# Two-layer attention trunk with sliding-window, latent and differential heads

A Trainium2 kernel in Tile, and a series of changes to it. Each change is traced through the code, then its result is given.

Each of the two layers streams its weights through `wraw` and `wsp`, splits them into high and low float32r parts, and accumulates three-term products in the four `psg` banks with `sweep`. The attention work is written as Python generators which `Lanes` keeps in a first-in first-out queue and runs on two lanes, one generator per lane; `sweep` steps the lanes between weight tiles, so lane matmuls fall between the projection matmuls. PE instructions keep the order in which the code issues them, while Tile schedules the other engines and sets every semaphore. Tags such as `p0`, `p1`, `pT0`, `qE0` and the PSUM tags `b0` and `b1` mostly belong to one lane, and `gy`, `k`, `v`, `rot`, `raw` and `et` are shared. The delays a generator yields decide when its next step is issued; conditions such as `tabled[0]`, `turned[g]` and `lanes.finish` decide what must have been issued first.

## The inputs

The reference program's inputs, by name, type and shape:

~~~text
x: float32 [1, 512, 2048]
positions: int32 [1, 512]
pre_norm_w: float32 [2, 2048]
post_norm_w: float32 [2, 2048]
w_in: float32 [2, 2048, 5952]
diff_lambda_q1: float32 [2, 64]
diff_lambda_k1: float32 [2, 64]
diff_lambda_q2: float32 [2, 64]
diff_lambda_k2: float32 [2, 64]
diff_subln_w: float32 [2, 128]
sink_logits: float32 [2, 16]
mla_q_norm_w: float32 [2, 512]
mla_kv_norm_w: float32 [2, 512]
w_uq: float32 [2, 512, 768]
w_ukv: float32 [2, 512, 1024]
w_out: float32 [2, 2048, 2048]
~~~

## The kernel

This version passes the check below.

~~~python
import math
from collections import deque
from contextlib import ExitStack, nullcontext
import numpy as np
import concourse.bass as bass
import concourse.tile as tile
from concourse import mybir
from concourse.masks import make_identity
from concourse._compat import with_exitstack
F32 = mybir.dt.float32
F32R = mybir.dt.float32r
I32 = mybir.dt.int32
AF = mybir.ActivationFunctionType
ALU = mybir.AluOpType
AX = mybir.AxisListType
P = 128
S = 512
NB = S // P
DM = 2048
KT = DM // P
DEPTH = 2
NEG = -1e30
EPS = 1e-6
SUB_EPS = 1e-5
MAGIC = 12582912.0
RSQRT_SEED = 0x5F3759DF
A_Q, A_K, A_V, A_G = 0, 512, 1024, 1536
B_Q, B_K, B_G = 2048, 3072, 3328
C_Q, C_KV, C_KR, C_G = 4352, 4864, 5376, 5440
_NAMES = ["x", "positions", "pre_norm_w", "post_norm_w", "w_in", "diff_lambda_q1",
          "diff_lambda_k1", "diff_lambda_q2", "diff_lambda_k2", "diff_subln_w", "sink_logits",
          "mla_q_norm_w", "mla_kv_norm_w", "w_uq", "w_ukv", "w_out"]
def two_pi_pieces():
    from fractions import Fraction
    two_pi = Fraction("6.28318530717958647692528676655900576839433879875021")
    out, rest = [], two_pi
    for gran in (10, 23, 36):
        part = Fraction(int(rest * 2 ** gran), 2 ** gran)
        out.append(float(part))
        rest -= part
    out.append(float(rest))
    return out
class Lanes:
    def __init__(self):
        self.now = 0.0
        self.queue = deque()
        self.lane = [None, None]
    def add(self, fn, *args):
        task = {"make": lambda lane: fn(lane, *args), "ready": 0.0, "until": None, "done": False}
        self.queue.append(task)
        return task
    def step(self, i, draw=True):
        if self.lane[i] is None:
            if not self.queue or not draw:
                return False
            task = self.queue.popleft()
            task["gen"] = task["make"](i)
            self.lane[i] = task
        task = self.lane[i]
        if task["ready"] > self.now or (task["until"] is not None and not task["until"]()):
            return False
        task["until"] = None
        try:
            got = next(task["gen"])
        except StopIteration:
            task["done"] = True
            self.lane[i] = None
            return True
        if callable(got):
            task["until"] = got
        else:
            task["ready"] = self.now + got
        return True
    def tick(self):
        for i in range(2):
            self.step(i)
    def finish_until(self, cond, draw=lambda: True):
        while not cond():
            if not (self.step(0, draw()) | self.step(1, draw())):
                ready = [t["ready"] for t in self.lane if t is not None and t["ready"] > self.now]
                assert ready, "a lane waits for something that is issued later"
                self.now = min(ready)
    def finish(self, *tasks):
        self.finish_until(lambda: all(t["done"] for t in tasks),
                          lambda: any(t is q for t in tasks for q in self.queue))
@with_exitstack
def trunk(ctx: ExitStack, tc: tile.TileContext, ins, inv_freq, out):
    nc = tc.nc
    PS = bass.MemoryType.PSUM
    const = ctx.enter_context(tc.tile_pool(name="const", bufs=1))
    w2 = ctx.enter_context(tc.tile_pool(name="w2", bufs=1))
    wraw = ctx.enter_context(tc.tile_pool(name="wraw", bufs=N_RAW))
    wsp = ctx.enter_context(tc.tile_pool(name="wsp", bufs=N_SPLIT))
    small = ctx.enter_context(tc.tile_pool(name="small", bufs=8))
    layer_c = ctx.enter_context(tc.tile_pool(name="layer_c", bufs=1))
    psg = ctx.enter_context(tc.tile_pool(name="psg", bufs=4, space=PS))
    psa = ctx.enter_context(tc.tile_pool(name="psa", bufs=2, space=PS))
    dram = ctx.enter_context(tc.tile_pool(name="dram", bufs=1, space=bass.MemoryType.DRAM))
    def slot(name, tag, dt=F32, shape=(P, S)):
        return w2.tile(list(shape), dt, name=name, tag=tag, bufs=SLOTS[tag])
    def bank(name, lane):
        return psa.tile([P, S], F32, name=name, tag=f"b{lane}")
    def sm(name, n=4, dt=F32):
        return small.tile([P, n], dt, name=name, tag=f"sm{n}")
    lanes = Lanes()
    V = nc.vector
    A = nc.scalar
    def late(ins, pin=True):
        if pin:
            tc.keep_in_program_order(ins)
    def mm(out_, a, b, start, stop):
        lanes.now += max(0.107, 0.417e-3 * math.prod(b.shape[1:]))
        nc.tensor.matmul(out_, a, b, start=start, stop=stop, skip_group_check=True)
    def transpose(out_, in_):
        lanes.now += 0.107
        nc.tensor.transpose(out_, in_, ident)
    def split(hi, lo, src, scale=None, behind=False, E=V):
        if scale is None:
            late(A.copy(hi, src), behind)
            E.tensor_tensor(lo, src, hi.bitcast(F32), op=ALU.subtract)
        else:
            late(A.activation(hi, src, AF.Copy, scale=scale), behind)
            E.scalar_tensor_tensor(lo, src, scale, hi.bitcast(F32), op0=ALU.mult, op1=ALU.subtract)
    def rsqrt(x, name, n=4):
        y, u = sm(name, n), sm("rsq_u", n)
        V.tensor_scalar(u.bitcast(I32), x.bitcast(I32), 1, None, op0=ALU.arith_shift_right)
        V.tensor_scalar(y.bitcast(I32), u.bitcast(I32), -1, RSQRT_SEED, op0=ALU.mult, op1=ALU.add)
        for _ in range(3):
            V.tensor_tensor(u, y, y, op=ALU.mult)
            V.scalar_tensor_tensor(u, u, -0.5, x, op0=ALU.mult, op1=ALU.mult)
            V.scalar_tensor_tensor(y, u, 1.5, y, op0=ALU.add, op1=ALU.mult)
        return y
    ident = const.tile([P, P], F32, name="ident")
    make_identity(nc, ident)
    act_hi = const.tile([P, 2, KT, 256], F32R, name="act_hi")
    act_lo = const.tile([P, 2, KT, 256], F32R, name="act_lo")
    ones_r = const.tile([P, P], F32R, name="ones_r")
    ones_f = const.tile([P, 2], F32, name="ones_f")
    nc.gpsimd.memset(ones_f, 1.0)
    A.activation(ones_r, ident, AF.Copy, scale=0.0, bias=1.0)
    causal = const.tile([P, S], F32, name="causal")
    nc.gpsimd.memset(causal, 0.0)
    nc.gpsimd.affine_select(out=causal[:, 384:512], in_=causal[:, 384:512], pattern=[[-1, P]],
                            compare_op=ALU.is_ge, fill=NEG, base=0, channel_multiplier=1)
    band = const.tile([P, 256], F32, name="band")
    nc.gpsimd.memset(band, 0.0)
    nc.gpsimd.affine_select(out=band[:, 0:128], in_=band[:, 0:128], pattern=[[1, P]],
                            compare_op=ALU.is_gt, fill=NEG, base=0, channel_multiplier=-1)
    nc.gpsimd.affine_select(out=band[:, 128:256], in_=band[:, 128:256], pattern=[[-1, P]],
                            compare_op=ALU.is_ge, fill=NEG, base=0, channel_multiplier=1)
    x_mid = dram.tile([S, DM], F32, name="x_mid")
    y_spill = [dram.tile([P, 8, S], F32, name=f"y_spill{l}") for l in range(DEPTH)]
    tabs = [const.tile([P, NB, 64], F32, name=n) for n in ("cos", "sin")]
    pos_i = const.tile([P, NB], I32, name="pos_i")
    freq = slot("freq", "p1", shape=(P, 32))
    nc.gpsimd.dma_start(out=pos_i, in_=ins["positions"].rearrange("b (m p) -> p (b m)", p=P))
    nc.gpsimd.dma_start(out=freq, in_=inv_freq.partition_broadcast(P))
    tabled = [False]
    def rope_tables(lane):
        co, si = tabs
        pos = sm("pos", NB)
        V.tensor_copy(pos, pos_i)
        H = 32 * NB
        room = [slot("angles", "p0") for _ in range(2)]
        ang, r, t, *ks = (room[i // 4][:, H * (i % 4):H * (i % 4) + H] for i in range(6))
        for m in range(NB):
            V.tensor_scalar(ang[:, 32 * m:32 * m + 32], freq, pos[:, m:m + 1], None, op0=ALU.mult)
        pc = two_pi_pieces()
        V.tensor_copy(r, ang)
        for k, e in zip(ks, (22, 11, 0)):
            V.tensor_scalar(t, r, 1.0 / (2 * math.pi * 2.0 ** e), MAGIC, op0=ALU.mult, op1=ALU.add)
            V.tensor_scalar(k, t, -MAGIC, None, op0=ALU.add)
            if e:
                for j in range(3):
                    V.scalar_tensor_tensor(r, k, -pc[j] * 2.0 ** e, r, op0=ALU.mult, op1=ALU.add)
        V.tensor_copy(r, ang)
        for lev, j in ((0, 0), (1, 0), (0, 1), (2, 0), (1, 1), (0, 2), (2, 1), (1, 2), (0, 3), (2, 2)):
            V.scalar_tensor_tensor(r, ks[lev], -pc[j] * 2.0 ** (22, 11, 0)[lev], r,
                                   op0=ALU.mult, op1=ALU.add)
        V.tensor_scalar(t, r, 1.0 / (2 * math.pi), MAGIC, op0=ALU.mult, op1=ALU.add)
        V.tensor_scalar(t, t, -MAGIC, None, op0=ALU.add)
        for j in range(3):
            V.scalar_tensor_tensor(r, t, -pc[j], r, op0=ALU.mult, op1=ALU.add)
        lim = 3.1415925
        V.tensor_scalar(r, r, lim, -lim, op0=ALU.min, op1=ALU.max)
        V.tensor_scalar(t, r, -1.0, None, op0=ALU.mult)
        V.tensor_tensor(t, t, r, op=ALU.max)
        V.tensor_scalar(t, t, -1.0, math.pi / 2, op0=ALU.mult, op1=ALU.add)
        rv, tv = (z.rearrange("p (m f) -> p m f", f=32) for z in (r, t))
        yield L_TABLES
        late(A.activation(co[:, :, 0:32], tv, AF.Sin))
        late(A.activation(si[:, :, 32:64], rv, AF.Sin))
        V.tensor_copy(co[:, :, 32:64], co[:, :, 0:32])
        V.tensor_scalar(si[:, :, 0:32], si[:, :, 32:64], -1.0, None, op0=ALU.mult)
        tabled[0] = True
        yield 0.0
    def rope(dst, src, m, heads):
        co, si = tabs
        t = slot("rope", "et")[:, 0:heads * 64]
        sv, tv, dv = (x.rearrange("p (h d) -> p h d", d=64) for x in (src, t, dst))
        V.tensor_tensor(tv[:, :, 0:32], sv[:, :, 32:64],
                        si[:, m:m + 1, 0:32].broadcast_to([P, heads, 32]), op=ALU.mult)
        V.tensor_tensor(tv[:, :, 32:64], sv[:, :, 0:32],
                        si[:, m:m + 1, 32:64].broadcast_to([P, heads, 32]), op=ALU.mult)
        V.tensor_tensor(dv, sv, co[:, m:m + 1, :].broadcast_to([P, heads, 64]), op=ALU.mult)
        V.tensor_tensor(dst, dst, t, op=ALU.add)
    def rope_parts(src, heads=2):
        co, si = tabs
        t = slot("rope", "et")[:, 0:NB * heads * 64].rearrange("p (m c) -> p m c", m=NB)
        sv, tv = (z.rearrange("p m (h d) -> p m h d", d=64) for z in (src, t))
        def wide(table):
            d = table.shape[2]
            return table.rearrange("p m (o d) -> p m o d", o=1).broadcast_to([P, NB, heads, d])
        V.tensor_tensor(tv[:, :, :, 0:32], sv[:, :, :, 32:64], wide(si[:, :, 0:32]), op=ALU.mult)
        V.tensor_tensor(tv[:, :, :, 32:64], sv[:, :, :, 0:32], wide(si[:, :, 32:64]), op=ALU.mult)
        V.tensor_tensor(sv, sv, wide(co), op=ALU.mult)
        return t
    def doubled(dst, a, b, u):
        one, two = (z[:, :, 64 * u:64 * u + 64].rearrange("p m (o d) -> p m o d", o=1)
                    .broadcast_to([P, NB, 2, 64]) for z in (a, b))
        V.tensor_tensor(dst.rearrange("p m (o d) -> p m o d", o=2), one, two, op=ALU.add)
    ahead, behind, fine = [False], [True], [False]
    def stream(w, segs, nk, C, rows=0, before=None):
        for k0 in range(0, nk, 2):
            raw = wraw.tile([P, 2, S], F32, name="raw", tag="raw")
            c = 0
            for off, width in segs:
                nc.sync.dma_start(
                    out=raw[:, :, c:c + width],
                    in_=w[rows + k0 * P:rows + (k0 + 2) * P, off:off + width].rearrange("(k p) c -> p k c", p=P))
                c += width
            for i in range(2):
                if before:
                    before(rows // P + k0 + i)
                hi = wsp.tile([P, S], F32R, name="whi", tag="whi")[:, 0:C]
                lo = wsp.tile([P, S], F32R, name="wlo", tag="wlo")[:, 0:C]
                with (tc.high_priority() if ahead[0] else nullcontext()):
                    split(hi, lo, raw[:, i, 0:C], behind=behind[0], E=nc.gpsimd if ahead[0] or i else V)
                behind[0] = False
                yield k0 + i, hi, lo
    def three(out_ap, a, b, first, last):
        (ah, al), (bh, bl) = a, b
        mm(out_ap, ah, bh, start=first, stop=False)
        mm(out_ap, ah, bl, start=False, stop=False)
        mm(out_ap, al, bh, start=False, stop=last)
    def sweep(tiles, nk, jobs, after=None):
        def run(group):
            for job in jobs:
                for n, t in group:
                    job(t, n == 0, n == nk - 1)
                if fine[0] and job is not jobs[-1]:
                    lanes.tick()
            for n, t in group:
                if after:
                    after(n)
            lanes.tick()
        held = []
        for n, t in enumerate(tiles):
            held.append((n, t))
            if n in (0, nk - 2):
                continue
            run(held)
            held = []
    def act(k):
        return act_hi[:, :, k, :], act_lo[:, :, k, :]
    def act_block(k, m):
        c = slice((m % 2) * P, (m % 2) * P + P)
        return act_hi[:, m // 2, k, c], act_lo[:, m // 2, k, c]
    def cut(pair, j, n=P):
        return pair[0][:, j * n:(j + 1) * n], pair[1][:, j * n:(j + 1) * n]
    def gbanks(n):
        return [psg.tile([P, S], F32, name="g", tag="g") for _ in range(n)]
    def gemm_tok(block, w, segs, C, nk=KT, ms=range(NB), kruns=None, before=None):
        ps = gbanks(len(ms))
        def tiles():
            for k0, cnt in kruns or ((0, nk),):
                for k, hi, lo in stream(w, segs, cnt, C, k0 * P, before):
                    yield k0 + k, hi, lo
        sweep(tiles(), nk, [lambda t, a, z, p=p, m=m: three(p[:, 0:C], block(t[0], m), t[1:], a, z)
                            for p, m in zip(ps, ms)])
        return ps
    def gemm_T(rows, w, segs, nk=KT, after=None):
        ps = gbanks(4)
        sweep(stream(w, segs, nk, S), nk,
              [lambda t, a, z, p=p, j=j: three(p, cut(t[1:], j), rows(t[0]), a, z) for j, p in enumerate(ps)],
              after)
        return ps
    def silu(ps, rows, gate):
        t = slot("tanh", "et")
        V.tensor_tensor(gate, ps, rows, op=ALU.mult)
        A.activation(t, gate, AF.Tanh, scale=0.5)
        V.scalar_tensor_tensor(gate, t, 1.0, gate, op0=ALU.add, op1=ALU.mult)
    def stack_q(lane, tag, tok_tiles, c0):
        t = bank("qT", lane)
        for m in range(NB):
            transpose(t[:, m * P:(m + 1) * P], tok_tiles[m][:, c0:c0 + P])
        e, o = slot("qe", tag, F32R), slot("qo", tag, F32R)
        A.copy(e[0:64], t[0:64])
        A.copy(o[64:128], t[64:128])
        V.tensor_tensor(e[64:128], t[0:64], e[0:64].bitcast(F32), op=ALU.subtract)
        V.tensor_tensor(o[0:64], t[64:128], o[64:128].bitcast(F32), op=ALU.subtract)
        return e, o
    def dup_k(lane, tok_tiles, c0, tag="k"):
        t = bank("kT", lane)
        for m in range(NB):
            transpose(t[:, m * P:(m + 1) * P], tok_tiles[m][:, c0:c0 + P])
        hi, lo = slot("kh", tag, F32R), slot("kl", tag, F32R)
        split(hi, lo, t)
        return hi, lo
    def prob_slots(lane):
        a, b, d = (slot("p", f"p{lane}") for _ in range(3))
        return [a[:, 0:128], b[:, 0:256], a[:, 128:512], d]
    def causal_AV(lane, probs, v):
        def turn(js):
            t = bank("pT", lane)
            base = 0
            for j in js:
                for i in range(j, NB):
                    transpose(t[:, base + (i - j) * P:base + (i - j + 1) * P], probs[i][:, j * P:(j + 1) * P])
                base += (NB - j) * P
            hi, lo = slot("pTh", f"pT{lane}", F32R), slot("pTl", f"pT{lane}", F32R)
            split(hi[:, 0:base], lo[:, 0:base], t[:, 0:base])
            return hi, lo
        def use(js, pair):
            base = 0
            for j in js:
                n = (NB - j) * P
                c = slice(base, base + n)
                three(o[:, j * P:S], v(j), (pair[0][:, c], pair[1][:, c]), j == 0, j == 2)
                base += n
        last = turn((0,))
        yield L_SPLIT
        o = bank("oT", lane)
        for prev, js in (((0,), (1, 3)), ((1, 3), (2,))):
            use(prev, last)
            last = turn(js)
            yield L_SPLIT
        use((2,), last)
        return o
    def softmax_rows(p, scores, n, mask, scale, den=None):
        mx, nm, rec = (sm(z, 1) for z in ("mx", "nm", "rec"))
        given = den is not None
        den = den if given else sm("den", 1)
        V.tensor_tensor_reduce(p, scores, mask, 1.0, -3e38, op0=ALU.add, op1=ALU.max, accum_out=mx)
        V.tensor_scalar(nm, mx, scale, -1.0, op0=ALU.mult, op1=ALU.mult)
        A.activation(p, p, AF.Exp, bias=nm, scale=scale, accum_out=den)
        if given:
            return den
        V.reciprocal(rec, den)
        return rec
    def col_sums(t, sq):
        for m in range(NB):
            mm(t[:, 2 * m:2 * m + 2], sq[:, m * P:(m + 1) * P], ones_f, start=m == 0, stop=m == NB - 1)
        return t[:, 0:2 * NB].rearrange("p (m u) -> p m u", u=2)[:, :, 0]
    def diagonals(r, tag):
        rh, rl = sm("rh", NB, F32R), sm("rl", NB)
        V.tensor_copy(rh, r)
        V.tensor_tensor(rl, r, rh.bitcast(F32), op=ALU.subtract)
        dh, dl = slot("dh", tag, F32R), slot("dl", tag, F32R)
        eye = ident.rearrange("p (o k) -> p o k", o=1).broadcast_to([P, NB, P])
        for d, z in ((dh, rh.bitcast(F32)), (dl, rl)):
            V.tensor_tensor(d.rearrange("p (m k) -> p m k", k=P), eye,
                            z.rearrange("p (m o) -> p m o", o=1).broadcast_to([P, NB, P]), op=ALU.mult)
        return dh, dl
    def spread(t, diag):
        mm(t, ones_r, diag[0], start=True, stop=False)
        mm(t, ones_r, diag[1], start=False, stop=True)
    def column(name, l, n):
        t = layer_c.tile([P, n], F32, name=f"{name}{l}")
        if l == 0:
            nc.scalar.dma_start(out=t, in_=ins[name][l].rearrange("(k p) -> p k", p=P))
        else:
            late(nc.sync.dma_start(out=t, in_=ins[name][l].rearrange("(k p) -> p k", p=P)))
        return t
    def layer_constants(l):
        c = dict(qnw=column("mla_q_norm_w", l, 4), kvnw=column("mla_kv_norm_w", l, 4))
        lam_init = 0.8 - 0.6 * math.exp(-0.3 * l)
        sub = layer_c.tile([P, 1], F32, name=f"sub{l}")
        late(nc.sync.dma_start(out=sub, in_=ins["diff_subln_w"][l].rearrange("(p o) -> p o", o=1)))
        V.tensor_scalar(sub, sub, 0.5 * (1.0 - lam_init), None, op0=ALU.mult)
        sink = layer_c.tile([P, 16], F32, name=f"sink{l}")
        nsink = layer_c.tile([P, 16], F32, name=f"nsink{l}")
        late(nc.sync.dma_start(out=sink, in_=ins["sink_logits"][l].partition_broadcast(P)))
        V.tensor_scalar(nsink, sink, -1.0, None, op0=ALU.mult)
        lt = slot("lam_in", "et", shape=(P, 4, 64))
        for i, n in enumerate(("q1", "k1", "q2", "k2")):
            late(nc.sync.dma_start(out=lt[:, i, :], in_=ins["diff_lambda_" + n][l].partition_broadcast(P)))
        d, junk = sm("lam_d", 2), slot("lam_j", "et", shape=(P, 64))
        for i in range(2):
            V.tensor_tensor(junk, lt[:, 2 * i, :], lt[:, 2 * i + 1, :], op=ALU.mult)
            V.tensor_reduce(d[:, i:i + 1], junk, axis=AX.X, op=ALU.add)
        A.activation(d, d, AF.Exp)
        nlam = layer_c.tile([P, 1], F32, name=f"nlam{l}")
        V.tensor_tensor(nlam, d[:, 1:2], d[:, 0:1], op=ALU.subtract)
        V.tensor_scalar(nlam, nlam, -lam_init, None, op0=ALU.add)
        c.update(sub=sub, sink=sink, nsink=nsink, nlam=nlam)
        return c
    def row_scales(name, ssps):
        n = len(ssps)
        ss = sm(name + "_ss", n)
        for u, ssp in enumerate(ssps):
            V.tensor_reduce(ss[:, u:u + 1], ssp, axis=AX.X, op=ALU.add)
        V.tensor_scalar(ss, ss, 1.0 / DM, EPS, op0=ALU.mult, op1=ALU.add)
        return rsqrt(ss, name, n)
    def feed(half, xs, pre, r_in, there, first=False):
        done = [0, 0]
        def turn(lane, u):
            c = slice(u * P, u * P + P)
            for n in range(4):
                if there[0] <= n:
                    yield lambda: there[0] > n
                yield L_FEED if n == 0 else L_FEED2
                t = bank("hT", lane)
                for j in range(4):
                    transpose(t[:, j * P:(j + 1) * P], xs[n][u][:, j * P:(j + 1) * P])
                h = slot("h", f"pT{lane}").rearrange("p (k x) -> p k x", x=P)
                V.tensor_tensor(h, t.rearrange("p (k x) -> p k x", x=P),
                                pre[:, 4 * n:4 * n + 4].rearrange("p (k o) -> p k o", o=1).broadcast_to([P, 4, P]),
                                op=ALU.mult)
                split(act_hi[:, half, 4 * n:4 * n + 4, c], act_lo[:, half, 4 * n:4 * n + 4, c], h,
                      E=nc.gpsimd if first and u else V)
                done[u] += 1
            yield L_FEED2
        def scale(lane):
            yield L_SCALE
            ssps = [sm("ssp") for _ in range(2)]
            for n in range(4):
                for u in range(2):
                    sq = slot("sq", f"qE{lane}")
                    late(A.activation(sq, xs[n][u], AF.Square, accum_out=ssps[u][:, n:n + 1]), first)
                yield L_FEED2
            V.tensor_copy(r_in[:, 2 * half:2 * half + 2], row_scales("rin", ssps))
            yield 0.0
        return [lanes.add(turn, u) for u in range(2)], done, lanes.add(scale)
    def norm_rows(name, l, tag):
        rows = []
        for n in range(4):
            rows.append(slot(name, tag))
            nc.gpsimd.dma_start(out=rows[n], in_=ins[name][l, n * S:(n + 1) * S].partition_broadcast(P))
        return rows
    def layer(l, pre, norms, r_in, start=None):
        w_in, w_out, w_uq, w_ukv = (ins[n][l] for n in ("w_in", "w_out", "w_uq", "w_ukv"))
        gates = [None] * KT
        def gate_chunk(col, first, after=None):
            for j, ps in enumerate(gemm_T(act, w_in, [(col, S)], after=after)):
                gates[first + j] = slot("gate", "gy")
                silu(ps, r_rows, gates[first + j])
        kr, kb = [], []
        vb = [slot("vb", "v", F32R, (P, NB, P)) for _ in range(2)]
        def fed(half, k):
            if start and half == 0:
                start(k)
            tasks, done, _ = norms[half]
            lanes.finish_until(lambda: min(done) > k // 4,
                               lambda: any(t is q for t in tasks for q in lanes.queue))
        def keys(lane):
            yield L_KEYS
            if not tabled[0]:
                yield lambda: tabled[0]
            for g in range(2):
                split(vb[g][:, :, 0:64], vb[g][:, :, 64:128], kv_raw[:, :, 192 + 64 * g:256 + 64 * g])
            for c0, n in ((64, 2), (0, 1)):
                src = kv_raw[:, :, c0:c0 + 64 * n]
                t = rope_parts(src, n)
                kd = []
                for u in range(n):
                    kd.append(slot("kd", f"p{lane}").rearrange("p (m c) -> p m c", m=NB))
                    doubled(kd[u], src, t, u)
                yield L_ROPE
                for u in range(n):
                    pair = dup_k(lane, [kd[u][:, m] for m in range(NB)], 0, "k" if n == 2 else "kr")
                    (kb.append if n == 2 else kr.extend)(pair)
                    yield L_SPLIT
        def rotate_q(lane, g, m):
            yield L_TURN
            if not tabled[0]:
                yield lambda: tabled[0]
            rope(qt[g][m], qt[g][m], m, 8)
            yield L_TURN
            turned[g] += 1
        def queries(g, ps, ms):
            for t_ps, m in zip(ps, ms):
                qt[g][m] = slot("q_rot", "rot")
                A.activation(qt[g][m], t_ps, AF.Copy, scale=r_in[:, m:m + 1])
        turned = [0, 0]
        kv_raw = slot("kv_raw", "raw", shape=(P, NB, 320))
        qt = [[None] * NB for _ in range(2)]
        for half in range(2):
            ms = (2 * half, 2 * half + 1)
            ps = gemm_tok(act_block, w_in, [(C_KR, 64), (B_K, 256)], 320, ms=ms,
                          before=lambda k: fed(half, k))
            lanes.finish(norms[half][2])
            for t_ps, m in zip(ps, ms):
                A.activation(kv_raw[:, m, :], t_ps[:, 0:320], AF.Copy, scale=r_in[:, m:m + 1])
            if half == 0:
                c = layer_constants(l)
            queries(0, gemm_tok(act_block, w_in, [(B_Q, 512)], 512, ms=ms), ms)
        def sw_scores(lane, g, h, q):
            pt = [slot("p", f"p{lane}", shape=(P, 2, 256)) for _ in range(2)]
            mx, nm, es, den = (sm(z) for z in ("mx", "nm", "es", "den"))
            blocks = []
            for i0 in (0, 2):
                t = bank("sc", lane)
                for i in (i0, i0 + 1):
                    k0 = max(i - 1, 0) * P
                    c0, c1 = 256 * (i - i0) + (P if i == 0 else 0), 256 * (i - i0) + 256
                    cc = slice(i * P, (i + 1) * P)
                    mm(t[:, c0:c1], q[:, cc], kb[g][0][:, k0:(i + 1) * P], start=True, stop=False)
                    mm(t[:, c0:c1], q[:, cc], kb[g][1][:, k0:(i + 1) * P], start=False, stop=True)
                for i in (i0, i0 + 1):
                    b0 = P if i == 0 else 0
                    p = pt[i0 // 2][:, i - i0, b0:256]
                    V.tensor_tensor_reduce(p, t[:, 256 * (i - i0) + b0:256 * (i - i0) + 256], band[:, b0:256],
                                           1.0, -3e38, op0=ALU.add, op1=ALU.max, accum_out=mx[:, i:i + 1])
                    blocks.append(p)
            V.tensor_scalar(nm, mx, -(64.0 ** -0.5), c["nsink"][:, h:h + 1], op0=ALU.mult, op1=ALU.min)
            A.activation(es, nm, AF.Exp, bias=c["sink"][:, h:h + 1])
            for i in range(NB):
                A.activation(blocks[i], blocks[i], AF.Exp, bias=nm[:, i:i + 1], scale=64.0 ** -0.5,
                             accum_out=den[:, i:i + 1])
            V.tensor_tensor(den, den, es, op=ALU.add)
            V.reciprocal(den, den)
            for i in range(NB):
                V.tensor_scalar(blocks[i], blocks[i], den[:, i:i + 1], None, op0=ALU.mult)
            return pt
        def sw_pair(lane, g, pr):
            if turned[g] < NB or not kr:
                yield lambda: turned[g] == NB and kr
            qq = stack_q(lane, f"qE{lane}", qt[g], 128 * pr)
            yield L_SPLIT
            pts = []
            for u in range(2):
                pts.append(sw_scores(lane, g, 8 * g + 2 * pr + u, qq[u]))
                yield L_ROWS
            yield L_SW
            def turn(u, js):
                t = bank("pT", lane)
                base = 0
                for j in js:
                    for i in range(j, min(j + 2, NB)):
                        off = 128 if i == j else 0
                        transpose(t[:, base:base + P], pts[u][i // 2][:, i % 2, off:off + P])
                        base += P
                hi, lo = slot("pTh", f"pT{lane}", F32R), slot("pTl", f"pT{lane}", F32R)
                split(hi[:, 0:base], lo[:, 0:base], t[:, 0:base])
                return hi, lo
            def use(o, js, pair):
                base = 0
                for j in js:
                    n = (min(j + 2, NB) - j) * P
                    cc = slice(base, base + n)
                    for i in range(2):
                        mm(o[:, j * P:j * P + n], vb[g][:, j], pair[i][:, cc], start=j == 0 and i == 0,
                           stop=j == 3 and i == 1)
                    base += n
            k = 4 + 4 * g + pr
            for u in range(2):
                last = turn(u, (0, 2))
                yield L_SPLIT
                o = bank("oT", lane)
                use(o, (0, 2), last)
                last = turn(u, (1, 3))
                yield L_SPLIT
                use(o, (1, 3), last)
                rest = slot("rest", f"qE{lane}")
                A.copy(rest[0:64], o[64:128])
                if u == 0:
                    both = slot("both", f"qE{lane}")
                V.tensor_tensor(both[64 * u:64 * u + 64], o[0:64], rest[0:64], op=ALU.add)
            yield lambda: gates[k] is not None
            V.scalar_tensor_tensor(gates[k], both, 0.5, gates[k], op0=ALU.mult, op1=ALU.mult)
            nc.gpsimd.dma_start(out=y_spill[l][:, k - 4, :], in_=gates[k])
        ahead[0] = True
        r_rows = slot("r_rows", "Rin")
        r_sq = layer_c.tile([P, NB], F32, name=f"r_sq{l}")
        def spread_r(lane):
            V.tensor_tensor(r_sq, r_in, r_in, op=ALU.mult)
            d = diagonals(r_in, f"pT{lane}")
            yield L_SPLIT
            t = bank("R", lane)
            spread(t, d)
            A.copy(r_rows, t)
        lanes.add(spread_r)
        if start:
            lanes.add(rope_tables)
        lanes.add(keys)
        for m in range(NB):
            lanes.add(rotate_q, 0, m)
        pairs = [[lanes.add(sw_pair, 0, pr) for pr in range(4)]]
        gate_chunk(B_G, 4)
        gate_chunk(B_G + 512, 8)
        ps = gemm_tok(act_block, w_in, [(B_Q + 512, 512)], 512)
        lanes.finish(*pairs[0])
        queries(1, ps, range(NB))
        for m in range(NB):
            lanes.add(rotate_q, 1, m)
        pairs.append([lanes.add(sw_pair, 1, pr) for pr in range(4)])
        def latent(ps, norm_w):
            hi, lo, ssum = [], [], slot("ssum", "et")
            for j in range(4):
                hi.append(slot("ch", "gy", F32R))
                lo.append(slot("cl", "gy", F32R))
                sq = ssum if j == 0 else slot("sq", "et")
                A.activation(sq, ps[j], AF.Square)
                split(hi[j], lo[j], ps[j], norm_w[:, j:j + 1])
                if j:
                    V.tensor_tensor(ssum, ssum, sq, op=ALU.add)
            return hi, lo, ssum
        def latent_scale(lane, ssum, factor, out_):
            ms = sm("ms")
            V.tensor_tensor(ms, col_sums(bank("css", lane), ssum), r_sq, op=ALU.mult)
            V.tensor_scalar(ms, ms, 1.0 / 512, EPS, op0=ALU.mult, op1=ALU.add)
            V.scalar_tensor_tensor(out_, rsqrt(ms, "rlat"), factor, r_in, op0=ALU.mult, op1=ALU.mult)
            yield L_RSQRT
        qscale = layer_c.tile([P, NB], F32, name=f"qscale{l}")
        kvscale = layer_c.tile([P, NB], F32, name=f"kvscale{l}")
        R = slot("R", "raw")
        def kv_scale(lane, ssum):
            yield L_SPLIT
            yield from latent_scale(lane, ssum, 1.0, kvscale)
            d = diagonals(kvscale, f"pT{lane}")
            yield L_SPLIT
            t = bank("R", lane)
            spread(t, d)
            A.copy(R, t)
        def q_scale(lane, ssum):
            yield L_SPLIT
            yield from latent_scale(lane, ssum, 192.0 ** -0.5, qscale)
        ps = gemm_T(act, w_in, [(C_Q, S)])
        qh, ql, ssum = latent(ps, c["qnw"])
        scales = [lanes.add(q_scale, ssum)]
        ps = gemm_T(act, w_in, [(C_KV, S)])
        lanes.finish(*pairs[1], *scales)
        kvh, kvl, ssum = latent(ps, c["kvnw"])
        scales.append(lanes.add(kv_scale, ssum))
        ps = gemm_tok(lambda k, m: cut((qh[k], ql[k]), m), w_uq, [(192 * h + 128, 64) for h in range(4)], 256, nk=4)
        qr = []
        for m in range(NB):
            d = slot("qr", "rot")
            rope(d[:, 0:256], ps[m][:, 0:256], m, 4)
            qr.append(d)
        qrs = [None] * 4
        def rotary_q(lane, pr):
            yield L_SPLIT
            qrs[2 * pr:2 * pr + 2] = stack_q(lane, f"qE{pr}", qr, 128 * pr)
            yield L_SPLIT
        stacks = [lanes.add(rotary_q, pr) for pr in range(2)]
        qn = []
        for ps in gemm_T(lambda k: (qh[k], ql[k]), w_uq, [(192 * h, 128) for h in range(4)], nk=4):
            t = (slot("qnh", "gy", F32R), slot("qnl", "gy", F32R))
            split(t[0], t[1], ps)
            qn.append(t)
        def up_kv(pr, ready):
            ps = gbanks(4)
            def key_job(t, a, z, j):
                k, hi, lo = t
                three(ps[j], cut((hi, lo), 2 * j), (kvh[k], kvl[k]), a, z)
            def value_job(t, a, z, u):
                k, hi, lo = t
                hv, lv = (x.rearrange("p (h x) -> p h x", x=256)[:, :, 128:256] for x in (hi, lo))
                for m in (2 * u, 2 * u + 1):
                    three(ps[2 + u][:, (m % 2) * 256:(m % 2) * 256 + 256], cut((kvh[k], kvl[k]), m), (hv, lv),
                          a and m % 2 == 0, z and m % 2 == 1)
            sweep(stream(w_ukv, [(512 * pr, 512)], 4, 512), 4,
                  [lambda t, a, z, j=j: key_job(t, a, z, j) for j in range(2)]
                  + [lambda t, a, z, u=u: value_job(t, a, z, u) for u in range(2)])
            lanes.finish(*ready)
            kn = []
            vv = [(slot("vh", "v", F32R, (P, 2, 256)), slot("vl", "v", F32R, (P, 2, 256))) for _ in range(2)]
            for j in range(2):
                t = (slot("knh", "k", F32R), slot("knl", "k", F32R))
                kf = slot("kf", "et")
                V.tensor_tensor(kf, ps[j], R, op=ALU.mult)
                split(t[0], t[1], kf)
                kn.append(t)
            for m in range(NB):
                split(vv[m // 2][0][:, m % 2, :], vv[m // 2][1][:, m % 2, :],
                      ps[2 + m // 2][:, (m % 2) * 256:(m % 2) * 256 + 256], kvscale[:, m:m + 1])
            return kn, vv
        def mla_head(lane, h, kn, vv):
            j = h % 2
            yield L_SPLIT
            probs = prob_slots(lane)
            for i in range(NB):
                t = bank("sc", lane)
                n = (i + 1) * P
                cc = slice(i * P, (i + 1) * P)
                three(t[:, 0:n], cut(qn[h], i), (kn[j][0][:, 0:n], kn[j][1][:, 0:n]), True, False)
                mm(t[:, 0:n], qrs[h][:, cc], kr[0][:, 0:n], start=False, stop=False)
                mm(t[:, 0:n], qrs[h][:, cc], kr[1][:, 0:n], start=False, stop=True)
                rec = softmax_rows(probs[i], t[:, 0:n], n, causal[:, S - n:S], qscale[:, i:i + 1])
                V.tensor_scalar(probs[i], probs[i], rec, None, op0=ALU.mult)
                if i == 1:
                    yield L_ROWS
            yield L_MLA
            o = yield from causal_AV(lane, probs, lambda b: cut(tuple(z[:, b % 2, :] for z in vv[b // 2]), j))
            yield lambda: gates[12 + h] is not None
            V.scalar_tensor_tensor(gates[12 + h], o, 0.5, gates[12 + h], op0=ALU.mult, op1=ALU.mult)
        kn, vv = up_kv(0, scales + stacks)
        heads = [lanes.add(mla_head, h, kn, vv) for h in (0, 1)]
        gate_chunk(C_G, 12)
        kn, vv = up_kv(1, heads)
        heads = [lanes.add(mla_head, h, kn, vv) for h in (2, 3)]
        for k in range(4, 12):
            gates[k] = slot("yb", "gy")
            nc.gpsimd.dma_start(out=gates[k], in_=y_spill[l][:, k - 4, :])
        stage = [0] * 5
        fine[0] = True
        heads_out = [None] * 4
        def da_head(lane, h, raw, vv):
            yield L_SPLIT
            yield lambda: h == 0 or stage[h - 1] >= 2
            rk, rq, rv = raw[:, 0], raw[:, 1], raw[:, 2]
            A.copy(vv[0], rv)
            t = rope_parts(rq)
            qd = slot("da_q", "rot").rearrange("p (m c) -> p m c", m=NB)
            V.tensor_tensor(qd, rq, t, op=ALU.add)
            yield L_ROPE
            t = rope_parts(rk)
            kd = []
            for u in range(2):
                kd.append(slot("da_k", "rot").rearrange("p (m c) -> p m c", m=NB))
                doubled(kd[u], rk, t, u)
            stage[h] = 1
            qq = stack_q(lane, f"qE{lane}", [qd[:, m] for m in range(NB)], 0)
            yield L_ROPE
            kk = [dup_k(lane, [kd[0][:, m] for m in range(NB)], 0)]
            V.tensor_tensor(vv[1], rv, vv[0].bitcast(F32), op=ALU.subtract)
            stage[h] = 1.5
            yield L_SPLIT
            kk.append(dup_k(lane, [kd[1][:, m] for m in range(NB)], 0))
            yield L_SPLIT
            dens = layer_c.tile([P, NB], F32, name="dens", tag=f"dens{h % 2}")
            probs = prob_slots(lane)
            for i in range(NB):
                n = (i + 1) * P
                cc = slice(i * P, (i + 1) * P)
                p1 = slot("p", f"p{lane}")[:, 0:n]
                recs = []
                for u in range(2):
                    t = bank("sc", lane)
                    mm(t[:, 0:n], qq[u][:, cc], kk[u][0][:, 0:n], start=True, stop=False)
                    mm(t[:, 0:n], qq[u][:, cc], kk[u][1][:, 0:n], start=False, stop=True)
                    recs.append(softmax_rows((probs[i], p1)[u], t[:, 0:n], n, causal[:, S - n:S], 64.0 ** -0.5,
                                             den=None if u else dens[:, i:i + 1]))
                V.scalar_tensor_tensor(recs[1], recs[1], c["nlam"], recs[0], op0=ALU.mult, op1=ALU.mult)
                V.scalar_tensor_tensor(probs[i], p1, recs[1], probs[i], op0=ALU.mult, op1=ALU.add)
                if i < 3:
                    yield L_ROWS
            stage[h] = 2
            yield L_DA
            o = yield from causal_AV(lane, probs, lambda b: (vv[0][:, b, :], vv[1][:, b, :]))
            sq = slot("sq", f"p{lane}")
            heads_out[h] = slot("on", "gy")
            A.activation(sq, o, AF.Square)
            A.activation(heads_out[h], o, AF.Copy, scale=c["sub"])
            yield L_ROWS
            ms = sm("ms")
            V.reciprocal(dens, dens)
            V.scalar_tensor_tensor(ms, col_sums(bank("css", lane), sq), 1.0 / 128, dens, op0=ALU.mult, op1=ALU.mult)
            V.tensor_tensor(ms, ms, dens, op=ALU.mult)
            V.tensor_scalar(ms, ms, 1.0, SUB_EPS, op0=ALU.mult, op1=ALU.add)
            r = rsqrt(ms, "rsub")
            V.tensor_tensor(r, r, dens, op=ALU.mult)
            d = diagonals(r, f"pT{lane}")
            yield L_RSQRT + L_SPLIT
            t = bank("R", lane)
            spread(t, d)
            V.tensor_tensor(heads_out[h], heads_out[h], t, op=ALU.mult)
        das = []
        def split_y(k):
            split(act_hi[:, :, k, :], act_lo[:, :, k, :], gates[k].rearrange("p (h t) -> p h t", h=2))
        for h in range(4):
            ps = gemm_tok(
                act_block, w_in, [(A_K + 128 * h, 128), (A_Q + 128 * h, 128), (A_V + 128 * h, 128)], 384)
            if h == 0:
                lanes.finish(*heads)
            if h > 1:
                lanes.finish(das[h - 2])
            if h > 0:
                lanes.finish_until(lambda: stage[h - 1] > 1)
            raw = slot("da_raw", "raw", shape=(P, 3, NB, P))
            vv = (slot("vh", "v", F32R, (P, NB, P)), slot("vl", "v", F32R, (P, NB, P)))
            for m in range(NB):
                A.activation(raw[:, :, m, :], ps[m][:, 0:384].rearrange("p (k c) -> p k c", k=3), AF.Copy,
                             scale=r_in[:, m:m + 1])
            das.append(lanes.add(da_head, h, raw, vv))
        gate_chunk(A_G, 0, lambda k: split_y(k) if k >= 4 else None)
        def late_y(k):
            if k == 0:
                lanes.finish(*das)
            while done[0] < 4 and das[done[0]]["done"]:
                j = done[0]
                V.tensor_tensor(gates[j], heads_out[j], gates[j], op=ALU.mult)
                split_y(j)
                done[0] += 1
        done = [0]
        fine[0] = False
        final = l + 1 == DEPTH
        post = norm_rows("post_norm_w", l, "k")
        nxt = None if final else column("pre_norm_w", l + 1, KT)
        ssp = [sm("ssp") for _ in range(NB)]
        ob = [[None] * NB for _ in range(4)]
        def out_chunk(n, ms):
            ps = gemm_tok(act_block, w_out, [(n * S, S)], S, ms=ms, kruns=((4, 12), (0, 4)),
                          before=late_y if n == 0 else None)
            for t, m in zip(ps, ms):
                sq = slot("sq", "et")
                A.activation(sq, t, AF.Square, accum_out=ssp[m][:, n:n + 1])
                ob[n][m] = slot("ob", "gy")
                V.tensor_tensor(ob[n][m], t, post[n], op=ALU.mult)
        def finish(lane, groups, there):
            src, dst = (ins["x"][0] if l == 0 else x_mid), (out[0] if final else x_mid)
            def here(m, n):
                return slice(m * P, (m + 1) * P), slice(n * S, (n + 1) * S)
            xo = {}
            for m, n in [(m, n) for ms in groups for n in range(4) for m in ms]:
                xo[m, n] = slot("xo", f"p{m % 2}")
                nc.sync.dma_start(out=xo[m, n], in_=src[here(m, n)])
            scales = [row_scales("rout", [ssp[m] for m in ms]) for ms in groups]
            for ms, r in zip(groups, scales):
                for n in range(4):
                    for u, m in enumerate(ms):
                        late(V.scalar_tensor_tensor(ob[n][m], ob[n][m], r[:, u:u + 1], xo[m, n],
                                                    op0=ALU.mult, op1=ALU.add), len(groups) == 1)
                        nc.sync.dma_start(out=dst[here(m, n)], in_=ob[n][m])
                    there[0] += 1
                    yield L_FINISH
        for n in range(N_FULL):
            out_chunk(n, range(NB))
        norms = []
        r_next = None if final else layer_c.tile([P, NB], F32, name=f"r_in{l + 1}")
        for half in range(2):
            ms = (2 * half, 2 * half + 1)
            end = final and half == 1
            for n in range(N_FULL, 4):
                out_chunk(n, ms)
            ahead[0] = False
            there = [0]
            last = lanes.add(finish, [(m,) for m in ms] if end else [ms], there)
            if not final:
                norms.append(feed(half, [[ob[n][m] for m in ms] for n in range(4)], nxt, r_next, there))
        if final:
            lanes.finish(last)
        return nxt, norms, r_next
    r_in = layer_c.tile([P, NB], F32, name="r_in0")
    norms = []
    pre = column("pre_norm_w", 0, KT)
    loads = [(half, n) for half in range(2) for n in range(4)]
    xs = [[[None] * 2 for _ in range(4)] for _ in range(2)]
    there = [[0], [0]]
    def load():
        half, n = loads.pop(0)
        for u in range(2):
            m = 2 * half + u
            xs[half][n][u] = slot("x0", "gy")
            late(nc.sync.dma_start(out=xs[half][n][u], in_=ins["x"][0, m * P:(m + 1) * P, n * S:(n + 1) * S]))
        there[half][0] += 1
        if n == 0:
            norms.append(feed(half, xs[half], pre, r_in, there[half], half == 0))
    def start(k):
        if loads and k % 2 == 0:
            load()
    for _ in range(N_LOAD):
        load()
    state = layer(0, pre, norms, r_in, start)
    for l in range(1, DEPTH):
        state = layer(l, *state)
SLOTS = {"gy": 16, "kr": 2, "p0": 4, "p1": 4, "pT0": 2, "pT1": 2, "qE0": 2, "qE1": 2, "k": 4, "v": 4,
         "rot": 4, "raw": 1, "et": 4, "Rin": 1}
N_RAW = 3
N_SPLIT = 4
L_SPLIT = 2.6
L_ROWS = 3.0
L_ROPE = 3.0
L_SW = 5.0
L_MLA = 7.0
L_DA = 4.5
N_LOAD = 2
L_KEYS = 5.0
L_TABLES = 14.0
L_TURN = 2.4
L_SCALE = 1.0
L_FEED = 4.0
L_FEED2 = 1.0
L_FINISH = 4.0
N_FULL = 2
L_RSQRT = 4.0
def kernel(**inputs):
    import concourse.bacc as bacc
    from concourse.bass_utils import run_bass_kernel_spmd
    nc = bacc.Bacc("TRN2", target_bir_lowering=False, num_devices=1)
    arrays, aps = {}, {}
    for name in _NAMES:
        a = np.ascontiguousarray(np.asarray(inputs[name]))
        arrays[name] = a
        aps[name] = nc.dram_tensor(name, a.shape, mybir.dt.from_np(a.dtype), kind="ExternalInput").ap()
    freq = np.power(10000.0, -np.arange(0, 64, 2) / 64.0).astype(np.float32)
    arrays["inv_freq"] = freq
    inv = nc.dram_tensor("inv_freq", freq.shape, F32, kind="ExternalInput").ap()
    out = nc.dram_tensor("out", (1, S, DM), F32, kind="ExternalOutput").ap()
    with tile.TileContext(nc) as tc:
        with tc.manual_schedule(engines={mybir.EngineType.PE}):
            trunk(tc, aps, inv, out)
    r = run_bass_kernel_spmd(nc, [arrays], core_ids=[0])
    return r.results[0]["out"]
~~~

## The check

Each version is built for the chip and then run in the instruction-level simulator with its race detector on. The run must end, and the outputs must be finite and agree with the reference within bounds. A version can fail by a data race (a PSUM bank conflict among them), a semaphore race, a deadlock, NaN or inf, wrong values, a read of memory that it has not written, or a refusal by the build. The simulator fills memory that was never written with NaN and refuses most reads of bytes that still belong to an earlier tile. Tile gives a tile its slot at its first write; tiles of one tag take their slots in the order in which the code first writes them, while other ready work may be reordered; a deadlock over slots is found when the kernel is built.

## Change 1, to the kernel above

~~~diff
--- before.py
+++ after.py
@@ -472,11 +472,11 @@
                     (kb.append if n == 2 else kr.extend)(pair)
                     yield L_SPLIT
         def rotate_q(lane, g, m):
-            yield L_TURN
+            yield L_SPLIT
             if not tabled[0]:
                 yield lambda: tabled[0]
             rope(qt[g][m], qt[g][m], m, 8)
-            yield L_TURN
+            yield L_ROPE
             turned[g] += 1
         def queries(g, ps, ms):
             for t_ps, m in zip(ps, ms):
@@ -879,7 +879,6 @@
 N_LOAD = 2
 L_KEYS = 5.0
 L_TABLES = 14.0
-L_TURN = 2.4
 L_SCALE = 1.0
 L_FEED = 4.0
 L_FEED2 = 1.0
~~~

The change replaces the two `L_TURN` delays in `rotate_q` with `L_SPLIT` before the rotation and `L_ROPE` after it, and deletes the `L_TURN` constant. Two things are to be checked: whether every name that the lane tasks read is still defined when they run, and whether the issue order that `Lanes` now produces lets each tile of `p0`, `p1` and `et` get its slot without waiting for a later PE instruction.

The two reads of `L_TURN` are the `yield L_TURN` lines of `rotate_q`, and the diff rewrites both. Their replacements stand at module level as `L_SPLIT = 2.6` and `L_ROPE = 3.0`, assigned before `kernel` is called, so every name resolves.

The queue is first in, first out; in the first layer it holds `spread_r`, `rope_tables`, `keys`, four `rotate_q`, four `sw_pair`, and the second layer adds no `rope_tables`. `rope_tables` holds two of four `p0` slots, and `freq` one of `p1`. While it sleeps on `L_TABLES`, the other lane holds `spread_r`, which writes `pT` tiles, or `keys`, which stops at `yield lambda: tabled[0]` before its first `kd`. The `p` tiles of `keys` and `sw_pair` follow the lane: three `kd` in `keys`, four in a `sw_pair`, each transposed by the generator that wrote it.

`rope` writes and reads its `et` tile within four vector instructions with no yield between them; a waiting `ssum` leaves three of four `et` slots. `spread_r` is drawn ahead of every `rotate_q`, so `r_rows` keeps its place before `silu`. Each reused slot of these tags has all its readers issued ahead of its next writer.

Verdict: it passes the check.

Result: the version passed the check.

## Change 2, to the kernel above

~~~diff
--- before.py
+++ after.py
@@ -472,7 +472,7 @@
                     (kb.append if n == 2 else kr.extend)(pair)
                     yield L_SPLIT
         def rotate_q(lane, g, m):
-            yield L_TURN
+            yield L_SPLIT
             if not tabled[0]:
                 yield lambda: tabled[0]
             rope(qt[g][m], qt[g][m], m, 8)
~~~

The change makes the first delay in `rotate_q` `L_SPLIT` instead of `L_TURN`, and leaves the delay after `rope` as it was. Two things are to be checked: whether the order in which the two lanes draw and issue tasks lets each tile of `p0`, `p1` and `et` get its slot without waiting for a later PE instruction, and whether `rope` reads the tables only after `tabled[0]` is set.

The first delay grows from 2.4 to 2.6. `step` takes tasks with `popleft` and keeps one until `StopIteration`, so a delay moves neither the queue nor the order inside a generator; it moves how the two lanes interleave with each other and with the matmuls of `sweep`. In `p1`, `freq` waits alone for `rope_tables`. In `p0`, `angles` takes two of four slots. `keys` writes three `kd` tiles of its lane's tag and transposes each in `dup_k`; a `sw_pair` writes two tiles per head for two heads, four in all, and transposes them in `turn` before it ends. The `et` tile of `rope` is finished inside one step, and the `ssum` that waits for `q_scale` leaves three of the four `et` slots. No slot of these tags gets its next writer issued ahead of its readers, whatever the interleaving.

`rope_tables` stands before `keys`, and `keys` before `rotate_q`. `keys` cannot end while `tabled[0]` is false, so a lane comes free for `rotate_q` only after `tabled[0] = True`. That line follows the two `AF.Sin` activations, the copy into `co[:, :, 32:64]` and the negation into `si[:, :, 0:32]`. The reads in `rope` are therefore issued after all four writes.

Verdict: it passes the check.

Result: the version passed the check.

## Change 3, to the kernel above

~~~diff
--- before.py
+++ after.py
@@ -476,7 +476,7 @@
             if not tabled[0]:
                 yield lambda: tabled[0]
             rope(qt[g][m], qt[g][m], m, 8)
-            yield L_TURN
+            yield L_ROPE
             turned[g] += 1
         def queries(g, ps, ms):
             for t_ps, m in zip(ps, ms):
~~~

The change makes the delay after `rope` in `rotate_q` `L_ROPE` instead of `L_TURN`, and leaves the first delay as it was. Two things are to be checked: whether `turned[g]` reaches `NB` only after all four `rope` calls on `qt[g]` are issued, and whether the resulting lane order lets each `p0`, `p1` and `pT` tile get its slot without waiting for a later PE instruction.

Each `rotate_q` calls `rope` once, yields 3.0 where it yielded 2.4, and then executes `turned[g] += 1`. There are four such tasks per `g`, with `m` from 0 to 3, so `turned[g]` equals `NB`, which is 4, only when all four rotations are issued. `sw_pair` waits on `turned[g] == NB and kr` before `stack_q` transposes `qt[g]`. The rotations stand ahead of the pairs in the queue, so a waiting `sw_pair` never keeps one from being drawn.

`pT` has two slots per lane. `spread_r` fills both with `dh` and `dl`, and its own `spread` reads them. In `sw_pair` each `turn` fills both with `pTh` and `pTl`, and `use` reads them before the next `turn`. Of the four `p` slots per lane, `freq` takes one of `p1` and `rope_tables` two of `p0`, and their readers are issued before `tabled[0]` lets `keys` write there; `keys` takes three in sequence, and a pair four, transposed before it ends. These orders are fixed inside one generator or by a condition, so the longer delay leaves every slot's readers ahead of its next writer.

Verdict: it passes the check.

Result: the version passed the check.
